# A change to a kernel

A Trainium2 kernel in raw Bass for eight cores. Each change is traced through the code before it is run; then its result is given, and at the end why.

## The inputs

From the reference program:

~~~python
D_MODEL = 1024
BATCH = 1
SEQ = 128
DEPTH = 2
DEC_BATCH = 1
DEC_SEQ = 512
PAST_LEN = 256
GRID_W = 64
HEAD_DIM = 64
RET_HEADS = 4
RWKV_HEADS = 8
MLSTM_HEADS = 4
RET_W = RET_HEADS * HEAD_DIM
RWKV_W = RWKV_HEADS * HEAD_DIM
MLSTM_W = MLSTM_HEADS * HEAD_DIM
MIX_W = RET_W + RWKV_W + MLSTM_W
RWKV_DECAY_RANK = 64
RWKV_A_RANK = 64
RWKV_GATE_RANK = 128
MLSTM_GATES = 2 * 2 * MLSTM_HEADS
RET_IN = 4 * RET_W
RWKV_IN = 3 * RWKV_W + RWKV_DECAY_RANK + RWKV_A_RANK + RWKV_GATE_RANK
MLSTM_IN = 4 * MLSTM_W + MLSTM_GATES
IN_COLS = RET_IN + RWKV_IN + MLSTM_IN
CHUNK = 128
ROPE_BASE = 10000.0
PEER_HEADS = 8
PEER_NKEYS = 128
PEER_EXPERTS = PEER_NKEYS * PEER_NKEYS
PEER_QDIM = 256
PEER_HALF = PEER_QDIM // 2
PEER_TOPK = 16
PEER_BLOCK = 128
DEEPNORM_ALPHA = (2 * DEPTH) ** 0.25
DEEPNORM_BETA = (8 * DEPTH) ** -0.25
LN_EPS = 1e-5
kernel_name = 'hybrid_ret_rwkv7_mlstm_peer_dit_step'
~~~

The reference program's inputs, by name, type and shape, before any split over the cores:

~~~text
x_prompt: float32 [1, 128, 1024]
x_sample: float32 [1, 512, 1024]
c: float32 [1, 1024]
state_ret: float32 [1, 2, 2, 4, 64, 64]
state_rwkv: float32 [1, 2, 2, 8, 64, 64]
state_mlstm_c: float32 [1, 2, 2, 4, 64, 64]
state_mlstm_n: float32 [1, 2, 2, 4, 64]
state_mlstm_m: float32 [1, 2, 2, 4]
c_ctx: float32 [1024]
w_mod: float32 [2, 1024, 6144]
b_mod: float32 [2, 6144]
w_in: float32 [2, 1024, 3856]
w_out: float32 [2, 1024, 1024]
ret_decay: float32 [2, 2, 4]
ret_gn: float32 [2, 2, 256]
rwkv_mu: float32 [2, 1792]
rwkv_w0: float32 [2, 2, 512]
rwkv_w_up: float32 [2, 2, 64, 512]
rwkv_a0: float32 [2, 2, 512]
rwkv_a_up: float32 [2, 2, 64, 512]
rwkv_g_up: float32 [2, 128, 512]
rwkv_kk: float32 [2, 512]
rwkv_ka: float32 [2, 512]
rwkv_rk: float32 [2, 512]
rwkv_gn: float32 [2, 2, 512]
mlstm_conv: float32 [2, 3, 512]
mlstm_gate_bias: float32 [2, 2, 2, 4]
mlstm_gn: float32 [2, 2, 256]
ln1: float32 [2, 2, 1024]
ln2: float32 [2, 2, 1024]
peer_wq: float32 [2, 1024, 2048]
peer_keys: float32 [2, 8, 2, 128, 128]
peer_u: float32 [2, 16384, 1024]
peer_v: float32 [2, 16384, 1024]
~~~

## The kernel

This version passes the check below. Parts that the changes do not touch are left out, as marked.

~~~python
from contextlib import ExitStack
import concourse.bass as bass
from concourse import mybir
P = 128
D_MODEL = 1024
KC = D_MODEL // P
NT = 4
TOK = NT * P
CORES = 8
LAT_CORES = 6
PRE_CORES = CORES - LAT_CORES
OWN_TILES = NT // 2
HALF_CORES = LAT_CORES // 2
HALF = OWN_TILES * P
LAT_ROWS = -(-HALF // HALF_CORES)
PRE_ROWS = P // PRE_CORES
OWN = 88
DEPTH = 2
# ... lines 19 to 23 left out
EXPERTS = P * P
# ... lines 25 to 31 left out
DENSE = NT - 1
TD = DENSE * P
NBATCH = TD // NB
GRP = 4
NGRP = P // GRP
NPRM = 46
AHEAD = GRP - 1
HID = GRP - 1
EXP_AFTER = (9, 17, 26)
# ... lines 41 to 50 stand in the diff
U32 = mybir.dt.uint32
F32R = mybir.dt.float32r
ALU = mybir.AluOpType
ACT = mybir.ActivationFunctionType
AX = mybir.AxisListType.X
ds = bass.ds
def tile(nc, ctx, name, shape, dt=F32):
    return ctx.enter_context(nc.sbuf_tensor(f"{name}_{nc.next_id()}", shape, dt))
class Chain:
    def __init__(self, eng, sem, before=0):
        self.eng, self.sem, self.before, self.n = eng, sem, before, 0
    def inc(self, ins):
        self.n += 1
        ins.then_inc(self.sem, 1)
    def sync(self):
        self.eng.wait_ge(self.sem, self.before + self.n)
    def __call__(self, ins):
        self.inc(ins)
        self.sync()
class Phase:
# ... lines 71 to 79 left out
    def sb(self, name, shape, dt=F32):
        return tile(self.nc, self.ctx, name, shape, dt)
# ... lines 82 to 96 left out
            def _(sp):
                for to, given in loads:
                    sp.dma_start(to, given).then_inc(ph.sem("loaded"), 16)
                sp.wait_ge(ph.sem("loaded"), 16 * len(loads))
        ph.meet()
def build(nc, D):
    with ExitStack() as ctx:
        def sb(name, shape, dt=F32):
            return tile(nc, ctx, name, shape, dt)
        PS = ctx.enter_context(nc.psum_tensor("PS", [P, 8, 512], F32))
        ident = sb("ident", [P, P])
# ... lines 108 to 116 left out
        row_loaded = [ctx.enter_context(nc.semaphore(f"row{b}_loaded")) for b in range(BUFS_DENSE + BUFS_OWN)]
# ... lines 118 to 120 left out
        for layer in range(DEPTH):
            last = layer == DEPTH - 1
            src = X if layer else D["x"]
            with ExitStack() as mixer:
                def mb(name, shape, dt=F32):
                    return tile(nc, mixer, name, shape, dt)
                B = {"chan": mb("chan", [P, CT, COLS]),
# ... lines 128 to 130 left out
                    hh, hl = tile(nc, part, "h_hi", [P, KC, TOK], F32R), tile(nc, part, "h_lo", [P, KC, TOK], F32R)
# ... lines 132 to 137 left out
                B["Y"] = mb("Y", [P, NT, D_MODEL])
# ... lines 139 to 146 left out
            with ExitStack() as ex:
                def eb(name, shape, dt=F32):
                    return tile(nc, ex, name, shape, dt)
                if last:
                    hrow = eb("hrow", [P, D_MODEL])
                    picks = eb("picks", [P, 3, P])
                    with nc.sbuf_tensor("h3T", [P, KC, P], F32) as h3T:
                        normalise(nc, XOWN, h3T, modT, 16, PS, ident, 1)
# ... lines 155 to 161 stand in the diff
                    picks = eb("picks", [P, 3, P])
                    hh, hl = eb("hh", [P, KC, TOK], F32R), eb("hl", [P, KC, TOK], F32R)
                    with nc.sbuf_tensor("h2T", [P, KC, TOK], F32) as h2T:
                        normalise(nc, X, h2T, modT, 16, PS, ident, NT, hh, hl)
                        token_rows(nc, h2T, DENSE, hrow, PS, ident)
                    with nc.sbuf_tensor("slots", [P, 3, TD], F32) as slots:
                        route(nc, D, layer, hh, hl, PS, ident, NT, picks, slots)
                    ffn = eb("ffn", [P, NT, D_MODEL])
                    experts(nc, D, layer, hh, hl, ffn, hrow, picks, row_loaded[:BUFS_DENSE], PS)
                    finish(nc, D, layer, ffn, X, X, grow, PS, ones, NT, (modT, scond, ident))
MOD_W = 2 * D_MODEL
# ... lines 173 to 181 left out
        mm = pe.matmul(PS[0:1, bank + c, :], scond[:, n % KC, :], wm[:, n % 3, c * 512:(c + 1) * 512], start=(n % KC == 0), stop=False)
# ... lines 183 to 200 left out
        mm = pe.transpose(PS[:, 4, j:j + 1], M["mrow"][:, j * P:(j + 1) * P], ident[0:1, 0:1])
# ... lines 202 to 206 left out
def keep_columns(dve, S, cols, modT, first):
# ... lines 208 to 210 left out
    scale = modT[:, first + 8:first + 16]
    dve.tensor_scalar(scale, scale, 1.0, None, ALU.add).then_inc(S("mod_ready"), 1)
    dve.wait_ge(S("mod_ready"), 2)
def normalise(nc, X, hT, modT, first, PS, ident, nt, hi=None, lo=None, columns=None):
    with Phase(nc, "x_loaded stats_ready var_ready root_ready inv_ready norm_ready turned cols_act cols_dve hi_ready lo_ready " + ("cond_loaded silu_ready " + MOD_COLUMNS if columns else "")) as ph:
        S = ph.sem
# ... lines 217 to 226 left out
        def turned(t, k):
# ... lines 228 to 231 left out
        with nc.Block() as block:
            @block.sync
            def _(sp):
                if columns:
                    sp.dma_start(cond[:], D["cond"]).then_inc(S("cond_loaded"), 16)
                    load_columns(sp, S, D, 0, M)
                else:
                    load_rows(sp)
            @block.vector
            def _(dve):
# ... lines 242 to 253 left out
                def norm(t):
                    if t >= 2:
                        dve.wait_ge(S("turned"), t - 1)
                    dve.tensor_scalar(xn[:, t % 2, :], x[:, t, :], mv[:, t, 0:1], rs[:, 1, t:t + 1], ALU.subtract, ALU.mult).then_inc(S("norm_ready"), 1)
# ... lines 258 to 280 left out
            def _(act):
# ... lines 282 to 287 left out
                for t in range(nt):
                    act.wait_ge(S("turned"), t + 1)
                    for k in range(HALF_K):
                        act.activation(hT[:, k, cols(t)], turned(t, k), ACT.Identity,
                                       scale=modT[:, first + 8 + k:first + 9 + k], bias=modT[:, first + k:first + k + 1]).then_inc(S("cols_act"), 1)
# ... lines 293 to 298 left out
            def _(pe):
                if columns:
                    pe.wait_ge(S("silu_ready"), 1)
                    make_columns(pe, S, PS, scond, ident, ones, M)
                    pe.wait_ge(S("mod_ready"), 2)
                for t in range(nt):
                    pe.wait_ge(S("norm_ready"), t + 1)
                    for k in range(KC):
                        mm = pe.transpose(turned(t, k), xn[:, t % 2, k * P:(k + 1) * P], ident[:])
                    mm.then_inc(S("turned"), 1)
        ph.meet()
def project_in(nc, D, layer, hh, hl, B, edge, PS):
    chan, tokm, prm = B["chan"], B["tokm"], B["prm"]
    NCH, TW = len(TOKEN_PARTS), max(w for _, w, _ in TOKEN_PARTS)
    own = layer == DEPTH - 1
# ... lines 314 to 322 left out
    with Phase(nc, "prm_loaded pads_zero wa_loaded wb_loaded ta_loaded tb_loaded hi_ready split acc_ready acc_read tacc_ready tacc_read edge_cut") as ph:
        S = ph.sem
# ... lines 325 to 330 left out
        with nc.Block() as block:
# ... lines 332 to 398 left out
            def _(dve):
# ... lines 400 to 409 left out
                second = chan[:, :, P + 1:P + 2]
# ... lines 411 to 414 left out
def prepare(nc, D, layer, B, modT, scond, grow, PS, ident, ones):
    chan, tokm, prm, kkn, gates = B["chan"], B["tokm"], B["prm"], B["kkn"], B["gates"]
    with Phase(nc, "c_loaded shifted conv_ready silu_done low_done key_ready square_ready sums_ready root_ready z_ready ln_ready "
                   "bias_loaded w0_loaded w1_loaded w2_loaded w_used rows_ready rows_kept cols_ready mod_ready dve_step act_step") as ph:
        S = ph.sem
# ... lines 420 to 435 left out
        with nc.Block() as block:
            @block.sync
            def _(sp):
                for to, given in loads:
                    sp.dma_start(to, given).then_inc(S("c_loaded"), 16)
                sp.dma_start(bmod[:], D["b_mod"][layer][0:1, MOD_W:3 * MOD_W]).then_inc(S("bias_loaded"), 16)
                load_mod(sp, S, D, layer, wm, (1, 2))
# ... lines 443 to 486 left out
            def _(act):
# ... lines 488 to 496 left out
                for part in range(2):
                    act.wait_ge(S("rows_ready"), part + 1)
                    rows = PS[0:1, 4 * part:4 * part + 4, :].rearrange("p b n -> p (b n)")
# ... lines 500 to 527 left out
def rwkv(nc, D, layer, B, keep, PS, ident, ones):
    with ExitStack() as ctx:
        W = {n: tile(nc, ctx, "r_" + n, s) for n, s in {
            "tri": [P, 2, 257],
            "strict": [P, 2, P], "near": [P, 2, P],
            "incl": [P, 2, P], "strictT": [P, 2, P],
            "lvl": [P, 4, P],
            "lora": [P, 2, 512],
# ... lines 536 to 546 left out
        with Phase(nc, "loaded zeroed") as ph:
            with nc.Block() as block:
                @block.sync
                def _(sp):
                    for to, given in loads:
                        sp.dma_start(to, given).then_inc(ph.sem("loaded"), 16)
                    sp.wait_ge(ph.sem("loaded"), 16 * len(loads))
                @block.gpsimd
                def _(pool):
                    zeroed = [B["Y"], B["rwkv_hist"], B["la_hist"], B["m_hist"]]
                    for part in zeroed:
                        pool.memset(part[:], 0.0).then_inc(ph.sem("zeroed"), 1)
                    pool.wait_ge(ph.sem("zeroed"), len(zeroed))
# ... lines 560 to 568 left out
def rwkv_tiles(nc, B, W, PS, ident, ones, keep, slots):
# ... lines 570 to 576 left out
    with Phase(nc, "dve_step " + " ".join(f"{n}{d}" for n in names.split() for d in range(2))) as ph:
        def S(name, d):
            return ph.sem(f"{name}{d}")
# ... lines 580 to 585 left out
        with nc.Block() as block:
            @block.scalar
            def _(act):
                def minus_rhs(half, d):
                    act.wait_ge(S("rh_ready", d), half + 1)
                    act.activation(W["L"][d][:, 0:2, :].rearrange("p j (x n) -> p x j n", x=2), parity(d, 0, HD), ACT.Copy,
                                   scale=-1.0).then_inc(S("rhn_ready", d), 1)
# ... lines 593 to 650 left out
            def _(dve):
                ch = Chain(dve, ph.sem("dve_step"))
                def start_state(d, js):
                    kept = keep[:, ds(steps[d], 1), way[d]]
# ... lines 655 to 679 left out
                for half in range(2):
                    for d in range(2):
                        E, G = W["E"][d], W["G"][d]
# ... lines 683 to 688 left out
                    for d in range(2):
                        L, E, ET = W["L"][d], W["E"][d], W["ET"][d]
# ... lines 691 to 736 left out
            def _(pool):
                for half in range(2):
                    for k, out in enumerate(("E", "ET", "E")):
                        for d in range(2):
                            last = (S("pow_ready", d), 3 * half + 3), (S("zp_ready", d), 3 * half + 3), (S("merge_ready", d), 6 * half + 1)
                            pool.wait_ge(*last[k])
                            pool.tensor_tensor(W[out][d][:], W["L"][d][:], bc(W["lvl"][:, k + 1, :], 1, 4), ALU.mult).then_inc(S("lm_ready", d), 1)
            @block.tensor
            def _(pe):
# ... lines 746 to 760 left out
                def step_out(half, d):
                    KR, G, s0, vt, L = (W[n][d] for n in ("KR", "G", "s0", "vt", "L"))
# ... lines 763 to 804 left out
                for half in range(2):
# ... lines 806 to 822 left out
                    for k in range(4):
                        for d in range(2):
                            E, ET, Z = (W[n][d] for n in ("E", "ET", "Z"))
# ... lines 826 to 877 left out
        def sb(name, shape, dt=F32):
            return tile(nc, ctx, name, shape, dt)
        W = {n: sb("l_" + n, s) for n, s in {
            "cum": [P, 2, P], "negm": [P, 2, P], "dist": [P, 2, P], "pos": [P, 2, 3],
            "rdec": [P, 8], "wret": [P, 2, 4, P], "fret": [P, 2, 3, 4],
            "state": [P, 2, 4, HD + 1],
            "m": [P, 2, 4]}.items()}
# ... lines 885 to 898 left out
                def _(pool):
                    for d in range(2):
                        pool.memset(W["va"][d][:], 1.0).then_inc(S("zeroed"), 1)
                    pool.wait_ge(S("zeroed"), 2)
                @block.sync
                def _(sp):
                    for to, given in loads:
                        sp.dma_start(to, given).then_inc(S("loaded"), 16)
                    sp.wait_ge(S("loaded"), 16 * len(loads))
                @block.scalar
                def _(act):
                    act.wait_ge(S("loaded"), 16 * len(loads))
                    act.activation(W["rdec"][:], W["rdec"][:], ACT.Exp).then_inc(S("lg_ready"), 1)
                    act.wait_ge(S("dist_ready"), 1)
                    act.activation(W["wret"][:], W["wret"][:], ACT.Exp).then_inc(S("w_ready"), 1)
                    act.activation(W["fret"][:], W["fret"][:], ACT.Exp).then_inc(S("w_ready"), 1)
                    act.wait_ge(S("w_ready"), 2)
# ... lines 916 to 950 left out
        S = ph.sem
        with nc.Block() as block:
            @block.gpsimd
            def _(pool):
                for d in dirs:
                    for i, c0 in enumerate((512, ML_V)):
                        pool.tensor_copy(W["va"][d][:, 4 * i:4 * i + 4, 0:HD], tokm[:, ds(tiles[d], 1), c0:c0 + 256].rearrange("p a (h n) -> p (a h) n", h=4)).then_inc(S("v_ready"), 1)
# ... lines 958 to 996 left out
                    dve.tensor_tensor(diag[:], bc(ident[:], 1, 4), bc(c[:], 2, P), ALU.mult).then_inc(S("diag_ready"), 1)
# ... lines 998 to 1096 left out
def mix_out(nc, D, layer, B, src, dst, grow, PS, ident, ones, sel=None, own_idx=None, own_loaded=None):
# ... lines 1098 to 1100 left out
    own = sel is not None
    nt = OWN_TILES if own else NT
    outs, ys = (1, nt) if own else (nt, 2)
    with Phase(nc, SEMS) as ph:
        S = ph.sem
        W = {n: ph.sb("m_" + n, s) for n, s in {
            "wo": [P, KC, D_MODEL], "gup": [P, 512], "gn": [P, 2, D_MODEL], "ln": [P, 2, D_MODEL], "hsel": [P, 2],
            "gb": [P, D_MODEL], "x": [P, D_MODEL], "y": [P, ys, D_MODEL], "sq": [P, D_MODEL], "T": [P, KC, P],
            "rk": [P, 4, P], "sil": [P, 256], "og": [P, 256], "bon": [P, 8],
            "mean": [P, 16], "var": [P, 2, 16], "st": [P, 2, 6], "mv": [P, 2, 4]}.items()}
# ... lines 1111 to 1113 left out
        with nc.Block() as block:
# ... lines 1115 to 1158 left out
            def _(act):
# ... lines 1160 to 1173 left out
                def second(t):
# ... lines 1175 to 1187 left out
            def _(pe):
# ... lines 1189 to 1199 left out
                def turn(t):
# ... lines 1201 to 1203 left out
                    for k in range(KC):
                        turned, cols = PS[:, 6 + k // 4, (k % 4) * P:(k % 4 + 1) * P], slice(k * P, (k + 1) * P)
# ... lines 1206 to 1236 left out
            def _(dve):
# ... lines 1238 to 1265 left out
                def second(t):
# ... lines 1267 to 1292 left out
def route(nc, D, layer, hh, hl, PS, ident, nt, picks, slots=None):
    with ExitStack() as ctx:
        iota = tile(nc, ctx, "iota", [P, P])
        with ExitStack() as c2:
# ... lines 1297 to 1301 left out
            with Phase(nc, "e_ready exp_ready slots_ready slots_kept turned dve_step u0_loaded u1_loaded uhi_ready u_split h_ready gelu_ready "
                           "ahead0_stored ahead1_stored ahead2_stored ahead3_stored") as ph:
                K = {n: ph.sb("k_" + n, s, dt) for n, s, dt in (
# ... lines 1305 to 1315 left out
def queries_own(nc, D, layer, hT, scores, iota, PS):
    BUFS = 4
    with Phase(nc, "k_loaded acc_ready q_ready s_ready s_read " + " ".join(f"w{b}_loaded" for b in range(BUFS))) as ph:
        S = ph.sem
# ... lines 1320 to 1324 left out
            def _(sp):
                for g in range(16):
                    if g >= BUFS:
                        sp.wait_ge(S("acc_ready"), g - BUFS + 1)
                    sp.dma_start(wt[:, g % BUFS], D["wq"][layer, g]).then_inc(S(f"w{g % BUFS}_loaded"), 16)
                    if g == 0:
                        sp.dma_start(keys[:], D["keys"][layer]).then_inc(S("k_loaded"), 16)
                        sp.dma_start(iota[:], D["c_iota"]).then_inc(S("k_loaded"), 16)
# ... lines 1333 to 1369 left out
        S = ph.sem
# ... lines 1371 to 1377 left out
            def _(sp):
                sp.dma_start(keys[:], D["keys"][layer]).then_inc(S("k_loaded"), 16)
                sp.dma_start(iota[:], D["c_iota"]).then_inc(S("k_loaded"), 16)
                for i in range(0, 8):
                    for b in range(2):
                        sp.wait_ge(S("split"), i * 2 + b + 1)
                        sp.dma_start(wt[:, b], D["wq"][layer, i * 2 + b]).then_inc(S(WL[b]), 16)
# ... lines 1385 to 1415 left out
            def _(pool):
                pool.sem_inc(S("split"), 2)
                for i in range(0, 8):
                    for b in range(2):
                        pool.wait_ge(S("hi_ready"), i * 2 + b + 1)
                        pool.tensor_tensor(wl[:, b], wt[:, b], wh[:, b].bitcast(F32), ALU.subtract).then_inc(S("split"), 1)
            @block.scalar
            def _(act):
                for i in range(0, 8):
                    for b in range(2):
                        act.wait_ge(S(WL[b]), i * 16 + 16)
                        act.wait_ge(S("acc_ready"), i * 2 + b + 1)
                        act.activation(wh[:, b], wt[:, b], ACT.Copy).then_inc(S("hi_ready"), 1)
# ... lines 1429 to 1450 left out
def top_pairs(nc, D, ph, K, scores, slots, picks, iota, PS, ident, nt, ahead):
    S = ph.sem
    NEG = -3.0e38
    with nc.Block() as block:
# ... lines 1455 to 1471 left out
        def _(pool):
            for h in range(NGRP if ahead else 0):
                pool.wait_ge(S("uhi_ready"), h + 1)
                pool.tensor_tensor(K["ul"][:, h % 2].rearrange("p k n -> p (k n)"), K["u"][:, h % 2, :],
                                   K["uh"][:, h % 2].rearrange("p k n -> p (k n)").bitcast(F32), ALU.subtract).then_inc(S("u_split"), 1)
# ... lines 1477 to 1502 left out
        def _(dve):
# ... lines 1504 to 1525 left out
            def best(t):
# ... lines 1527 to 1537 left out
                ch.inc(dve.tensor_scalar(K["hi"][:], K["ti"][:], 3, None, ALU.logical_shift_right))
                ch(dve.tensor_scalar(K["lo"][:], K["ti"][:], 2, None, ALU.logical_shift_right))
                dve.tensor_tensor(tv[:], tv[:], bc(K["max"][:], 2, TOPK), ALU.subtract).then_inc(S("e_ready"), 1)
                at, row, start = K["at"][:], K["row"][:], K["start"][:]
                ch.inc(dve.tensor_copy(row, K["hi"][:]))
                ch(dve.tensor_copy(start, K["lo"][:]))
# ... lines 1544 to 1563 left out
                    ch(dve.tensor_tensor(K["one"][:], bc(hl[:, x].rearrange("p h k -> p (h k)"), 2, TOPK), bc(iota[:, 0:TOPK], 1, P), ALU.is_equal))
                    ch(dve.tensor_tensor(one4, one4, bc(i2[:, :, x, :], 2, TOPK), ALU.mult))
                    ch(dve.tensor_reduce(sl[:, x, :], K["one"][:], AX, ALU.add))
                dve.wait_ge(S("exp_ready"), t + 1)
                ch(dve.tensor_reduce(K["sum"][:], tv[:], AX, ALU.add))
                ch(dve.reciprocal(K["sum"][:], K["sum"][:]))
                dve.tensor_tensor(sl[:, 2, :].rearrange("p (h k) -> p h k", h=8), tv[:], bc(K["sum"][:], 2, TOPK), ALU.mult).then_inc(S("slots_ready"), 1)
# ... lines 1571 to 1604 left out
def spread(nc, D, slots, iota, PS):
    OCT = 8
    SLOTS = 4
    SETS = NB // OCT
    QB = NB // 4
    with Phase(nc, "cur_ready eq_ready a_ready b_ready w_ready w_read s0_stored s1_stored") as ph:
        S = ph.sem
        cur = ph.sb("cur", [P, 2, 3, NB])
        A, Bh = ph.sb("A", [P, SLOTS, OCT, P]), ph.sb("Bh", [P, SLOTS, OCT, P])
        Wt = ph.sb("Wt", [P, 2, P, NB])
        with nc.Block() as block:
            @block.scalar
            def _(act):
                for b in range(2):
                    act.sem_inc(S(f"s{b}_stored"), 16)
                def load(n, b):
                    act.activation(cur[:, b], slots[:, :, ds(n * NB, NB)], ACT.Copy).then_inc(S("cur_ready"), 1)
                def evacuate(i, b):
                    act.wait_ge(S(f"s{b}_stored"), i * 16 + 16)
                    for q in range(QB):
                        act.wait_ge(S("w_ready"), i * 2 * QB + b * QB + q + 2 * SLOTS + 1)
                        act.activation(Wt[:, b, :, 4 * q:4 * q + 4], PS[:, q % 8, :].rearrange("p (t e) -> p e t", t=4), ACT.Copy).then_inc(S("w_read"), 1)
# ... lines 1627 to 1636 left out
            def _(dve):
                dve.sem_inc(S("w_ready"), 2 * SLOTS)
                for i in range(0, NBATCH // 2):
                    for b in range(2):
                        dve.wait_ge(S("cur_ready"), i * 2 + b + 1)
                        for n in range(SETS):
                            s = (b * SETS + n) % SLOTS
                            rows = slice(n * OCT, (n + 1) * OCT)
                            dve.wait_ge(S("w_ready"), i * 2 * QB + b * QB + 2 * n + 2)
                            dve.tensor_tensor(A[:, s], bc(cur[:, b, 0, rows], 2, P), bc(iota[:], 1, OCT), ALU.is_equal).then_inc(S("eq_ready"), 1)
                            dve.tensor_tensor(Bh[:, s], bc(cur[:, b, 1, rows], 2, P), bc(iota[:], 1, OCT), ALU.is_equal).then_inc(S("b_ready"), 1)
            @block.gpsimd
            def _(pool):
                for i in range(0, NBATCH // 2):
                    for b in range(2):
                        for n in range(SETS):
                            s = (b * SETS + n) % SLOTS
                            pool.wait_ge(S("eq_ready"), i * 2 * SETS + b * SETS + n + 1)
                            pool.tensor_tensor(A[:, s], A[:, s], bc(cur[:, b, 2, n * OCT:(n + 1) * OCT], 2, P), ALU.mult).then_inc(S("a_ready"), 1)
# ... lines 1656 to 1671 left out
            def _(sp):
                for i in range(0, NBATCH // 2):
                    for b in range(2):
                        sp.wait_ge(S("w_read"), i * 2 * QB + (b + 1) * QB + 8)
                        sp.dma_start(D["wts"][i * 2 + b], Wt[:, b]).then_inc(S(f"s{b}_stored"), 16)
                for b in range(2):
                    sp.wait_ge(S(f"s{b}_stored"), 16 * (NBATCH // 2) + 16)
        ph.meet()
def experts(nc, D, layer, hh, hl, ffn, hrow, picks, row_loaded, PS):
    UB = 3
    SEMS = ("u0_loaded u1_loaded u2_loaded v0_loaded v1_loaded v2_loaded v3_loaded g_loaded a0_loaded a1_loaded uhi_ready u_split vhi_ready v_split v_last_split h_ready gelu_ready "
            "wf_ready whi_ready w_split o_ready o_read dve_step ")
    with Phase(nc, SEMS + GATHERED) as ph:
        S = ph.sem
        u = ph.sb("u", [P, UB, KC * P])
        uh, ul = ph.sb("uh", [P, 2, KC, P], F32R), ph.sb("ul", [P, 2, KC, P], F32R)
        v = ph.sb("v", [P, GRP, D_MODEL])
        vh, vl = ph.sb("vh", [P, GRP, D_MODEL], F32R), ph.sb("vl", [P, GRP, D_MODEL], F32R)
        g = ph.sb("g", [P, NBATCH, GRP, NB])
# ... lines 1691 to 1700 stand in the diff
        def tile_of(h):
            return h // HID * GRP + h % HID
        with nc.Block() as block:
            @block.sync
            def _(sp):
                for i in range(NGRP):
                    for e in range(GRP):
                        if e < HID:
# ... lines 1709 to 1717 left out
                        sp.dma_start(v[:, e, :], pv[:, t, :]).then_inc(S(f"v{e}_loaded"), 16)
# ... lines 1719 to 1724 left out
            def _(pe):
                def hidden(h):
                    pe.wait_ge(S("u_split"), h + 1)
                    if h >= 2:
                        pe.wait_ge(S("gelu_ready"), h - 1)
# ... lines 1730 to 1754 left out
            def _(act):
                def u_hi(h):
# ... lines 1757 to 1759 left out
                    act.activation(uh[:, h % 2].rearrange("p k n -> p (k n)"), u[:, h % UB, :], ACT.Copy).then_inc(S("uhi_ready"), 1)
                def step(i, e):
                    t, h = i * GRP + e, i * HID + e
                    if e < HID:
# ... lines 1764 to 1768 left out
                        act.activation(ge[:, h % 2, :], PS[:, h % 2, 0:TD], ACT.Gelu).then_inc(S("gelu_ready"), 1)
# ... lines 1770 to 1774 left out
                    act.activation(vh[:, e, :], v[:, e, :], ACT.Copy).then_inc(S("vhi_ready"), 1)
                    act.wait_ge(S("wf_ready"), t + 1)
                    act.activation(wh[:, e, :], wf[:, e % 2, :], ACT.Copy).then_inc(S("whi_ready"), 1)
# ... lines 1778 to 1782 left out
            def _(pool):
                pool.memset(ffn[:, 0:DENSE, :], 0.0).then_inc(S("o_read"), 1)
                for acc in (W["out"], W["sum"][:]):
                    pool.memset(acc, 0.0).then_inc(S("acc_zero"), 1)
                pool.wait_ge(S("index_ready"), 1)
                for n in range(ROWS):
                    fetch_row(pool, S, D, W, n)
                for i in range(NGRP):
                    for e in range(LAST):
                        pool.wait_ge(S("vhi_ready"), i * GRP + e + 1)
                        pool.tensor_tensor(vl[:, e, :], v[:, e, :], vh[:, e, :].bitcast(F32), ALU.subtract).then_inc(S("v_split"), 1)
# ... lines 1794 to 1797 left out
            def _(dve):
                def u_lo(h):
                    dve.wait_ge(S("uhi_ready"), h + 1)
                    b = h % 2
                    dve.tensor_tensor(ul[:, b].rearrange("p k n -> p (k n)"), u[:, h % UB, :], uh[:, b].rearrange("p k n -> p (k n)").bitcast(F32),
                                      ALU.subtract).then_inc(S("u_split"), 1)
                def add_outputs(i):
                    dve.wait_ge(S("o_read"), i * OT + 1)
                    row = i * ROWS
                    for o in range(OT):
# ... lines 1808 to 1810 left out
                        row = upto
                        dve.wait_ge(S("o_ready"), i * OT + o + 1)
                        acc = ffn[:, o // 2, (o % 2) * 512:(o % 2 + 1) * 512]
                        dve.tensor_tensor(acc, acc, PS[:, 4 + o % 4, :], ALU.add).then_inc(S("o_read"), 1)
                def step(i, e):
# ... lines 1816 to 1820 left out
                    if e < HID:
                        dve.wait_ge(S("gelu_ready"), h + 1)
# ... lines 1823 to 1825 left out
                        act = ga[:, i % 2, :]
                    dve.wait_ge(S("g_loaded"), i * 16 + 16)
                    if t >= 2:
                        dve.wait_ge(S("w_split"), t - 1)
                    dve.tensor_tensor(wf[:, e % 2, :].rearrange("p (n t) -> p n t", t=NB), act.rearrange("p (n t) -> p n t", t=NB),
                                      g[:, :, e, :], ALU.mult).then_inc(S("wf_ready"), 1)
                    if e == LAST:
                        dve.wait_ge(S("vhi_ready"), t + 1)
# ... lines 1834 to 1846 stand in the diff
    with Phase(nc, "turned kept") as ph:
        S = ph.sem
        with nc.Block() as block:
            @block.tensor
            def _(pe):
                for k in range(KC):
                    mm = pe.transpose(PS[:, k // 4, (k % 4) * P:(k % 4 + 1) * P], hT[:, k, t * P:(t + 1) * P], ident[:])
                mm.then_inc(S("turned"), 1)
            @block.scalar
            def _(act):
                act.wait_ge(S("turned"), 1)
                act.activation(hrow[:], PS[:, 0:2, :].rearrange("p b n -> p (b n)"), ACT.Copy).then_inc(S("kept"), 1)
# ... lines 1859 to 1958 stand in the diff
        S = ph.sem
        W = {n: ph.sb("f_" + n, s) for n, s in {"x": [P, nt, D_MODEL], "ln": [P, 2, D_MODEL], "st": [P, 2, 6], "mv": [P, nt, 4],
                                                 "gb": [P, D_MODEL]}.items()}
        if following:
            modT, scond, ident = following
            M = mod_tiles(ph)
        with nc.Block() as block:
            @block.sync
            def _(sp):
                for t in range(nt):
                    sp.dma_start(W["x"][:, t, :], src[t]).then_inc(S("x_loaded"), 16)
                sp.dma_start(W["ln"][:], row_bc(D["ln2"], layer)).then_inc(S("w_loaded"), 16)
                if following:
                    load_columns(sp, S, D, layer + 1, M)
            @block.tensor
            def _(pe):
                for i in range(2):
                    mm = pe.matmul(PS[:, 6 + i, :], ones[0:1, :], grow[:, 1, i * 512:(i + 1) * 512], start=True, stop=True)
                mm.then_inc(S("gb_made"), 1)
                if following:
                    make_columns(pe, S, PS, scond, ident, ones, M)
            @block.scalar
            def _(act):
                act.wait_ge(S("gb_made"), 1)
                act.activation(W["gb"][:], PS[:, 6:8, :].rearrange("p b n -> p (b n)"), ACT.Copy).then_inc(S("gbs_ready"), 1)
                for t in range(nt):
                    act.wait_ge(S("var_ready"), t + 1)
                    act.activation(W["mv"][:, t, 2:3], W["mv"][:, t, 2:3], ACT.Sqrt).then_inc(S("root_ready"), 1)
                for t in range(nt):
                    act.wait_ge(S("row_ready"), t + 1)
                    act.dma_start(dst[t], ffn[:, t, :]).then_inc(S("stored"), 16)
                act.wait_ge(S("stored"), 16 * nt)
            @block.gpsimd
            def _(pool):
                for t in range(nt):
                    pool.wait_ge(S("gbs_ready"), 1)
                    pool.tensor_tensor(ffn[:, t, :], ffn[:, t, :], W["gb"][:], ALU.mult).then_inc(S("scaled"), 1)
                pool.wait_ge(S("w_loaded"), 16)
                for t in range(nt):
                    pool.wait_ge(S("norm_ready"), t + 1)
                    pool.tensor_tensor(ffn[:, t, :], ffn[:, t, :], W["ln"][:, 0, :], ALU.mult).then_inc(S("gain_done"), 1)
                    pool.wait_ge(S("gain_done"), t + 1)
                    pool.tensor_tensor(ffn[:, t, :], ffn[:, t, :], W["ln"][:, 1, :], ALU.add).then_inc(S("row_ready"), 1)
            @block.vector
            def _(dve):
                ch = Chain(dve, S("dve_step"))
                dve.wait_ge(S("x_loaded"), 16 * nt)
                for t in range(nt):
                    dve.wait_ge(S("scaled"), t + 1)
                    ch(dve.scalar_tensor_tensor(ffn[:, t, :], W["x"][:, t, :], ALPHA, ffn[:, t, :], ALU.mult, ALU.add))
                    norm_rows(dve, S, ch, ffn[:, t, :], W["st"], W["mv"][:, t], t)
                if following:
                    turn_rows(dve, S, PS, modT, M)
# ... lines 2012 to 2040 left out
def core_constants(np, core):
# ... lines 2042 to 2044 left out
    own = own_rows(np, core)
# ... lines 2046 to 2059 left out
def core_layouts(np, I, core):
    L = DEPTH
    latent = core < LAT_CORES
    A = {}
# ... lines 2064 to 2072 left out
    def turned(a):
# ... lines 2074 to 2076 left out
    rw, ret, mc, mn, mm = [turned(a) for a in state]
# ... lines 2078 to 2084 left out
    A["prm"] = np.concatenate([
        cols(I["rwkv_mu"], 14), turned(I["rwkv_a0"]).reshape(L, 2, 4, P).transpose(0, 3, 1, 2).reshape(L, P, 8),
        cols(I["rwkv_kk"], 4), cols(I["rwkv_ka"], 4), cols(I["rwkv_rk"], 4),
        turned(I["mlstm_conv"]).reshape(L, 3, 4, P).transpose(0, 3, 2, 1).reshape(L, P, 12)], -1)
    A["gbias"] = np.repeat(turned(I["mlstm_gate_bias"]).reshape(L, 1, 16), P, 1)
    A["lora"] = turned(np.concatenate([I["rwkv_w_up"], I["rwkv_a_up"]], 2)).transpose(0, 2, 1, 3)
    A["w0"] = turned(I["rwkv_w0"]).reshape(L, 1, 2, 512)
    A["ret_decay"] = turned(I["ret_decay"]).reshape(L, 8)
    return {n: np.ascontiguousarray(a) for n, a in A.items()}
def layouts(np, I):
    L = DEPTH
    A = {}
    A["b_mod"] = I["b_mod"].reshape(L, 1, -1)
    A["w_mod"] = I["w_mod"]
    w = I["w_in"].reshape(L, KC, P, -1)
    ch = np.concatenate([w[..., 1024:2816], w[..., 2816:3328]], -1).reshape(L, KC, P, CT, P)
    A["w_ch"] = ch.transpose(0, 3, 2, 1, 4)
    A["w_out"] = I["w_out"]
    A["g_up"] = I["rwkv_g_up"]
    A["gn"] = np.concatenate([I["ret_gn"], I["rwkv_gn"], I["mlstm_gn"]], -1)
    A["ln1"], A["ln2"] = I["ln1"], I["ln2"]
# ... lines 2106 to 2113 stand in the diff
def kernel(**inputs):
    import numpy as np
    import concourse.bacc as bacc
    from concourse.bass_utils import run_bass_kernel_spmd as run
    I = {n: np.asarray(a) for n, a in inputs.items()}
    shared = {**layouts(np, I), **constants(np)}
    maps = [{**shared, **core_layouts(np, I, core), **core_constants(np, core)} for core in range(CORES)]
    nc = bacc.Bacc("TRN2", target_bir_lowering=False, num_devices=CORES)
    D = {n: nc.dram_tensor(n, a.shape, U32 if n == "c_own" else F32, kind="ExternalInput").ap() for n, a in maps[0].items()}
# ... lines 2123 to 2126 left out
    own = [out[c]["y"][0, :min(LAT_ROWS, HALF - c % HALF_CORES * LAT_ROWS)] for c in range(LAT_CORES)]
    latent = np.concatenate([*own[:HALF_CORES], np.concatenate(own[HALF_CORES:])[::-1]])
    prompt = np.concatenate([out[LAT_CORES + c]["y"][0, :PRE_ROWS] for c in range(PRE_CORES)])
# ... lines 2130 to 2142 left out
~~~

## The check

Each version is built for the chip and then run in the instruction-level simulator with its race detector on. The run must end, and the outputs must be finite and agree with the reference within bounds. A version can fail by a data race, a semaphore race, a deadlock, NaN or inf, wrong values, a read of memory that it has not written, or a refusal by the build. The simulator fills memory that was never written with NaN and refuses most reads of bytes that still belong to an earlier tile.

## Change 1, to the kernel above

~~~diff
--- before.py
+++ after.py
@@ -41,10 +41,9 @@
 TURN_AFTER = (17, 27)
 CAND_ROWS = ((0, 0, 1, 16), (16, 1, 4, 8), (40, 4, 8, 4), (56, 8, 16, 1))
 CANDS = 64
-PE_EVERY = 4
 HALF_K = KC // 2
 BUFS_DENSE = 8
-BUFS_OWN = 16
+BUFS_OWN = 14
 EPS = 1e-5
 ALPHA = (2 * DEPTH) ** 0.25
 F32 = mybir.dt.float32
@@ -155,7 +154,7 @@
                         token_rows(nc, h3T, 0, hrow, PS, ident)
                         route(nc, D, layer, h3T, None, PS, ident, 1, picks)
                     ffn = eb("ffn", [P, 1, D_MODEL])
-                    gathered(nc, D, layer, hrow, picks, ffn[:, 0, :], row_loaded[BUFS_DENSE:], PS, ident)
+                    gathered(nc, D, hrow, picks, ffn[:, 0, :], row_loaded[BUFS_DENSE:], PS, ident)
                     finish(nc, D, layer, ffn, XOWN, D["y"], grow, PS, ones, 1, None)
                 else:
                     hrow = eb("hrow", [P, D_MODEL])
@@ -1691,10 +1690,10 @@
         ge, wf = ph.sb("ge", [P, 2, TD]), ph.sb("wf", [P, 2, TD])
         ga = ph.sb("ga", [P, 2, TD])
         wh, wl = ph.sb("wh", [P, GRP, TD], F32R), ph.sb("wl", [P, GRP, TD], F32R)
-        W = gather_tiles(ph, hrow, picks, ffn[:, DENSE, :], P, row_loaded, 2 * P)
+        W = gather_tiles(ph, hrow, picks, ffn[:, DENSE, :], row_loaded)
         ROWS = 2 * P // NGRP
         ut, wts = D["ut"], D["wts"]
-        pv = D["pv"].rearrange("(l a e) n -> l a e n", l=DEPTH, a=P)[layer]
+        pv = D["pv"].rearrange("(a e) n -> a e n", a=P)
         OT = 2 * DENSE
         NHID = NGRP * HID
         LAST = GRP - 1
@@ -1834,13 +1833,13 @@
                         dve.tensor_tensor(vl[:, e, :], v[:, e, :], vh[:, e, :].bitcast(F32), ALU.subtract).then_inc(S("v_last_split"), 1)
                     dve.wait_ge(S("whi_ready"), t + 1)
                     dve.tensor_tensor(wl[:, e, :], wf[:, e % 2, :], wh[:, e, :].bitcast(F32), ALU.subtract).then_inc(S("w_split"), 1)
-                expert_numbers(dve, S, Chain(dve, S("dve_step")), W, layer)
+                expert_numbers(dve, S, Chain(dve, S("dve_step")), W)
                 u_lo(0)
                 for i in range(NGRP):
                     for e in range(GRP):
                         step(i, e)
                 add_outputs(NGRP - 1)
-                join_sums(dve, S, W, PS)
+                join_sums(dve, S, W)
                 dve.wait_ge(S("o_read"), NGRP * OT + 1)
         ph.meet()
 def token_rows(nc, hT, t, hrow, PS, ident):
@@ -1859,100 +1858,128 @@
                 act.wait_ge(S("kept"), 1)
         ph.meet()
 GATHERED = "index_ready dots dots_gelu weight_ready added acc_zero "
-def gather_tiles(ph, hrow, picks, out, rows, row_loaded, pe_every):
+def gather_tiles(ph, hrow, picks, out, row_loaded):
     bufs = len(row_loaded)
     W = {n: ph.sb("x_" + n, [P, P]) for n in ("number", "dot", "weight")}
     W |= {"index": ph.sb("x_index", [P, P], U32), "ring": ph.sb("x_ring", [P, bufs, D_MODEL]), "sum": ph.sb("x_sum", [P, D_MODEL])}
-    W |= {"hrow": hrow, "picks": picks, "out": out, "rows": slice(0, rows), "bufs": bufs, "row_loaded": row_loaded, "pe_every": pe_every}
+    W |= {"hrow": hrow, "picks": picks, "out": out, "bufs": bufs, "row_loaded": row_loaded}
     return W
 def fetch_row(pool, S, D, W, n):
     b, free = n % W["bufs"], n - W["bufs"] + 1
     if free > 0:
         pool.wait_ge(S("dots"), min(free, P))
     if free > P:
-        by_pe = (free - P) // W["pe_every"]
-        pool.wait_ge(S("added"), free - P - by_pe)
-        if by_pe:
-            pool.wait_ge(S("pe_added"), by_pe)
-    where = bass.IndirectOffsetOnAxis(W["index"][W["rows"], n % P:n % P + 1], 0)
-    pool.indirect_dma_start(W["ring"][W["rows"], b, :], None, D["pu" if n < P else "pv"], where).then_inc(W["row_loaded"][b], 16)
-def expert_numbers(dve, S, ch, W, layer):
+        pool.wait_ge(S("added"), free - P)
+    where = bass.IndirectOffsetOnAxis(W["index"][:, n % P:n % P + 1], 0)
+    pool.indirect_dma_start(W["ring"][:, b, :], None, D["pu" if n < P else "pv"], where).then_inc(W["row_loaded"][b], 16)
+def expert_numbers(dve, S, ch, W):
     ch(dve.memset(W["dot"][:], 0.0))
     ch(dve.scalar_tensor_tensor(W["number"][:], W["picks"][:, 0, :], float(P), W["picks"][:, 1, :], ALU.mult, ALU.add))
-    ch(dve.tensor_scalar(W["number"][:], W["number"][:], float(layer * EXPERTS), None, ALU.add))
     dve.tensor_copy(W["index"][:], W["number"][:]).then_inc(S("index_ready"), 1)
 def dot_gelu(act, S, W):
     act.wait_ge(S("dots"), P)
     act.activation(W["dot"][:], W["dot"][:], ACT.Gelu).then_inc(S("dots_gelu"), 1)
-def of_pe(W, s):
-    return s % W["pe_every"] == W["pe_every"] - 1
 def use_row(dve, S, W, n):
-    r, b = W["rows"], n % W["bufs"]
-    row = W["ring"][r, b, :]
+    b = n % W["bufs"]
+    row = W["ring"][:, b, :]
     if n == P:
         dve.wait_ge(S("dots_gelu"), 1)
         dve.tensor_tensor(W["weight"][:], W["dot"][:], W["picks"][:, 2, :], ALU.mult).then_inc(S("weight_ready"), 1)
         dve.wait_ge(S("weight_ready"), 1)
         dve.wait_ge(S("acc_zero"), 2)
-    if n >= P and of_pe(W, n - P):
-        return
     dve.wait_ge(W["row_loaded"][b], 16 * (n // W["bufs"] + 1))
     if n < P:
-        dve.tensor_tensor_reduce(row, row, W["hrow"][r, :], 1.0, 0.0, ALU.mult, ALU.add, W["dot"][r, n:n + 1]).then_inc(S("dots"), 1)
+        dve.tensor_tensor_reduce(row, row, W["hrow"][:], 1.0, 0.0, ALU.mult, ALU.add, W["dot"][:, n:n + 1]).then_inc(S("dots"), 1)
     else:
         s = n - P
-        before = s - s // W["pe_every"]
-        acc = (W["out"], W["sum"])[before % 2][r]
-        if before >= 2:
-            dve.wait_ge(S("added"), before - 1)
-        dve.scalar_tensor_tensor(acc, row, W["weight"][r, s:s + 1], acc, ALU.mult, ALU.add).then_inc(S("added"), 1)
-def join_sums(dve, S, W, PS):
-    r, own = W["rows"], P - P // W["pe_every"]
-    dve.wait_ge(S("added"), own)
-    dve.tensor_tensor(W["out"][r], W["out"][r], W["sum"][r, :], ALU.add).then_inc(S("added"), 1)
-    dve.wait_ge(S("added"), own + 1)
-    if own < P:
-        dve.wait_ge(S("pe_added"), P - own)
-        dve.tensor_tensor(W["out"][r], W["out"][r], PS[r, 0:2, :].rearrange("p b n -> p (b n)"), ALU.add).then_inc(S("added"), 1)
-        dve.wait_ge(S("added"), own + 2)
-def gathered(nc, D, layer, hrow, picks, out, row_loaded, PS, ident):
-    with Phase(nc, GATHERED + "dve_step diag_ready pe_added") as ph:
+        acc = (W["out"], W["sum"][:])[s % 2]
+        if s >= 2:
+            dve.wait_ge(S("added"), s - 1)
+        dve.scalar_tensor_tensor(acc, row, W["weight"][:, s:s + 1], acc, ALU.mult, ALU.add).then_inc(S("added"), 1)
+def join_sums(dve, S, W):
+    dve.wait_ge(S("added"), P)
+    dve.tensor_tensor(W["out"], W["out"], W["sum"][:], ALU.add).then_inc(S("added"), 1)
+    dve.wait_ge(S("added"), P + 1)
+def gathered(nc, D, hrow, picks, out, row_loaded, PS, ident):
+    BUFS = len(row_loaded)
+    with Phase(nc, "turned kept index_ready zeroed h_hi h_lo one_ready told dots gelu_ready weight_ready added") as ph:
         S = ph.sem
-        W = gather_tiles(ph, hrow, picks, out, OWN, row_loaded, PE_EVERY)
-        diag = ph.sb("x_diag", [P, 2, OWN])
-        r = W["rows"]
-        turns = [s for s in range(P) if of_pe(W, s)]
+        number, index = ph.sb("x_number", [P, P]), ph.sb("x_index", [P, P], U32)
+        second, gate = ph.sb("x_second", [P, P]), ph.sb("x_gate", [P, P])
+        ring = ph.sb("x_ring", [P, BUFS, 2 * D_MODEL])
+        hi, lo = ph.sb("x_hi", [P, D_MODEL], F32R), ph.sb("x_lo", [P, D_MODEL], F32R)
+        one = ph.sb("x_one", [P, P], F32R)
+        dot, act_of = ph.sb("x_dot", [P, OWN]), ph.sb("x_act", [P, OWN])
+        spot = ph.sb("x_spot", [P, 2, 2 * OWN])
+        told = lambda n: PS[:, 2 * (n % 2):2 * (n % 2) + 2, :].rearrange("p b n -> p (b n)")
+        sums = PS[0:OWN, 4:6, :]
+        u_row = lambda n: ring[:, n % BUFS, 0:D_MODEL]
+        v_row = lambda n, c: ring[:, n % BUFS, D_MODEL + c * 512:D_MODEL + (c + 1) * 512]
         with nc.Block() as block:
             @block.gpsimd
             def _(pool):
-                for acc in (out, W["sum"][:]):
-                    pool.memset(acc, 0.0).then_inc(S("acc_zero"), 1)
-                pool.wait_ge(S("index_ready"), 1)
-                for n in range(2 * P):
-                    fetch_row(pool, S, D, W, n)
+                pool.memset(spot[:], 0.0).then_inc(S("zeroed"), 1)
+                pool.wait_ge(S("index_ready"), 2)
+                for n in range(OWN):
+                    if n >= BUFS:
+                        pool.wait_ge(S("added"), n - BUFS + 1)
+                    pool.indirect_dma_start(ring[:, n % BUFS, :], None, D["puv"], bass.IndirectOffsetOnAxis(index[:, n:n + 1], 0)).then_inc(row_loaded[n % BUFS], 16)
+            @block.tensor
+            def _(pe):
+                def tell(n):
+                    if n >= 2:
+                        pe.wait_ge(S("dots"), n - 1)
+                    for c in range(2):
+                        for i, half in enumerate((hi, lo)):
+                            mm = pe.matmul(PS[:, 2 * (n % 2) + c, :], one[:, n:n + 1].to_broadcast([P, P]), half[:, c * 512:(c + 1) * 512],
+                                           start=(i == 0), stop=(i == 1))
+                    mm.then_inc(S("told"), 1)
+                for i in range(3):
+                    mm = pe.transpose(PS[:, 5 + i, 0:P], picks[:, i, :], ident[:])
+                mm.then_inc(S("turned"), 1)
+                pe.wait_ge(S("one_ready"), 1)
+                pe.wait_ge(S("h_lo"), 1)
+                tell(0)
+                tell(1)
+                for n in range(OWN):
+                    if n + 2 < OWN:
+                        tell(n + 2)
+                    pe.wait_ge(S("weight_ready"), n + 1)
+                    pe.wait_ge(row_loaded[n % BUFS], 16 * (n // BUFS + 1))
+                    for c in range(2):
+                        mm = pe.matmul(sums[:, c, :], spot[:, n % 2, OWN - n:2 * OWN - n], v_row(n, c), start=(n == 0), stop=(n == OWN - 1))
+                    mm.then_inc(S("added"), 1)
             @block.vector
             def _(dve):
-                expert_numbers(dve, S, Chain(dve, S("dve_step")), W, layer)
-                for n in range(2 * P):
-                    use_row(dve, S, W, n)
-                join_sums(dve, S, W, PS)
+                dve.wait_ge(S("kept"), 1)
+                dve.scalar_tensor_tensor(number[:], PS[:, 5, 0:P], float(P), second[:], ALU.mult, ALU.add).then_inc(S("index_ready"), 1)
+                dve.wait_ge(S("index_ready"), 1)
+                dve.tensor_copy(index[:], number[:]).then_inc(S("index_ready"), 1)
+                dve.wait_ge(S("h_hi"), 1)
+                dve.tensor_tensor(lo[:], hrow[:], hi[:].bitcast(F32), ALU.subtract).then_inc(S("h_lo"), 1)
+                for n in range(OWN):
+                    dve.wait_ge(S("told"), n + 1)
+                    dve.wait_ge(row_loaded[n % BUFS], 16 * (n // BUFS + 1))
+                    dve.tensor_tensor_reduce(u_row(n), u_row(n), told(n), 1.0, 0.0, ALU.mult, ALU.add, dot[:, n:n + 1]).then_inc(S("dots"), 1)
+                dve.wait_ge(S("added"), OWN)
+                dve.tensor_copy(out[0:OWN], sums.rearrange("p b n -> p (b n)")).then_inc(S("dots"), 1)
+                dve.wait_ge(S("dots"), OWN + 1)
             @block.scalar
             def _(act):
-                dot_gelu(act, S, W)
-                act.wait_ge(S("weight_ready"), 1)
-                for i, s in enumerate(turns):
-                    if i >= 2:
-                        act.wait_ge(S("pe_added"), i - 1)
-                    act.activation(diag[r, i % 2, :], ident[r, r], ACT.Copy, scale=W["weight"][r, s:s + 1]).then_inc(S("diag_ready"), 1)
-            @block.tensor
-            def _(pe):
-                for i, s in enumerate(turns):
-                    b = (P + s) % W["bufs"]
-                    pe.wait_ge(W["row_loaded"][b], 16 * ((P + s) // W["bufs"] + 1))
-                    pe.wait_ge(S("diag_ready"), i + 1)
-                    for c in range(2):
-                        mm = pe.matmul(PS[r, c, :], diag[r, i % 2, :], W["ring"][r, b, c * 512:(c + 1) * 512], start=(i == 0), stop=(i == len(turns) - 1))
-                    mm.then_inc(S("pe_added"), 1)
+                act.activation(hi[:], hrow[:], ACT.Copy).then_inc(S("h_hi"), 1)
+                act.activation(one[:], ident[:], ACT.Copy).then_inc(S("one_ready"), 1)
+                act.wait_ge(S("turned"), 1)
+                act.activation(second[:], PS[:, 6, 0:P], ACT.Copy).then_inc(S("kept"), 1)
+                act.activation(gate[:], PS[:, 7, 0:P], ACT.Copy).then_inc(S("kept"), 1)
+                act.wait_ge(S("kept"), 2)
+                act.wait_ge(S("zeroed"), 1)
+                for n in range(OWN):
+                    act.wait_ge(S("dots"), n + 1)
+                    act.activation(act_of[:, n:n + 1], dot[:, n:n + 1], ACT.Gelu).then_inc(S("gelu_ready"), 1)
+                    act.wait_ge(S("gelu_ready"), n + 1)
+                    if n >= 2:
+                        act.wait_ge(S("added"), n - 1)
+                    act.activation(spot[:, n % 2, OWN:OWN + 1], act_of[:, n:n + 1], ACT.Copy, scale=gate[:, n:n + 1]).then_inc(S("weight_ready"), 1)
         ph.meet()
 def finish(nc, D, layer, ffn, src, dst, grow, PS, ones, nt, following):
     with Phase(nc, "x_loaded w_loaded gb_made gbs_ready scaled var_ready root_ready norm_ready gain_done row_ready stored dve_step " + (MOD_COLUMNS if following else "")) as ph:
@@ -2106,8 +2133,8 @@
     A["wq"] = I["peer_wq"].reshape(L, KC, P, 16, P).transpose(0, 3, 2, 1, 4)
     A["keys"] = I["peer_keys"].reshape(L, 16, P, P).transpose(0, 3, 1, 2)
     A["ut"] = I["peer_u"][0].reshape(P, NGRP, GRP, KC, P).transpose(1, 4, 2, 3, 0)
-    A["pu"] = I["peer_u"].reshape(L * EXPERTS, D_MODEL)
-    A["pv"] = I["peer_v"].reshape(L * EXPERTS, D_MODEL)
+    A["pu"], A["pv"] = I["peer_u"][0], I["peer_v"][0]
+    A["puv"] = np.concatenate([I["peer_u"][1], I["peer_v"][1]], -1)
     return {n: np.ascontiguousarray(a) for n, a in A.items()}
 OUTS = {"y": (1, P, D_MODEL), "o_rwkv": (DEPTH, P, NT, 2, 4, HD), "o_la": (DEPTH, P, NT, 2, 4, HD + 1), "o_m": (DEPTH, NT, 2, 4)}
 SCRATCH = {"x_work": (NT, P, D_MODEL), "x_own": (1, P, D_MODEL), "wts": (NBATCH, P, P, NB), "ahead": (NGRP, P, TD)}
~~~

### Trace

1. Hunks in order.
 - Constants: `PE_EVERY` goes; `BUFS_OWN` 16 to 14, so 22 `row_loaded` semaphores.
 - Last-layer call: `gathered` loses `layer`; `ffn` stays `eb("ffn", [P, 1, D_MODEL])`.
 - `experts`: `gather_tiles` loses rows and pe_every; `pv` is viewed as `(a e) n`.
 - `expert_numbers`, `join_sums`: fewer arguments, no layer offset.
 - Helpers: the `rows` slice and PE share are removed.
 - `gathered` is rewritten: a `puv` ring [P,14,2048], `told` in PSUM banks 0-3, sums in banks 4-5, transposes in banks 5-7, and `spot`, `one`, `hi`, `lo`; semaphores turned, kept, zeroed, told, dots, weight_ready, added.
 - Host: `pu` and `pv` become layer 0 only, and `puv` holds layer 1.

2. Dense helpers. `experts` runs only at layer 0, where the old offset was `layer * EXPERTS` = 0, so the tables `I["peer_u"][0]` and `["peer_v"][0]` match. The old call had pe_every 2P = 256, so `of_pe` was never true for s<128 and `before` = s. The new `s % 2` and `added >= s - 1` are identical. In `fetch_row`, the old by_pe was (free-128)//256 = 0. `join_sums` had own = 128, hence waits 128 and 129, as now. Unchanged.

3. Space in `gathered`. The ring is 14*2048*4 = 114,688 bytes. `hi` and `lo` add 8,192; number, index, second, gate and one add 2,560; dot and act_of 704; spot 1,408. With hrow 4,096, picks 1,536 and ffn 4,096 the sum is about 137,280 bytes, against roughly 208 KiB usable. The persistent tiles are partly unseen, but the margin exceeds 70 KiB.

4. Start of `gathered`. PE transposes picks 0, 1 and 2 into banks 5, 6 and 7 and increments `turned`. ACT copies bank 6 to `second` (kept 1) and bank 7 to `gate` (kept 2). DVE waits kept>=1, then reads bank 5 while ACT may read bank 7: different banks, and PE then writes only banks 0-3. Number = picks0*128 + picks1, slot on partition and token on column. DVE waits index_ready 1 before casting, and Pool waits 2. Does PE overwrite bank 5 too early? The first sum matmul waits weight_ready>=1, which follows dots>=1, which DVE issues after waiting for the number op. Ordered.

5. Broadcast of h. `one[:, n:n+1].to_broadcast([P, P])` is a stationary operand whose columns are all unit vector n, so every output partition gets row n of hi+lo. PE waits one_ready 1 and h_lo 1; h_lo follows h_hi. Each bank gets one group, start at i=0 and stop at i=1. n=0 uses banks 0,1; n=1 uses banks 2,3; n=2 returns to 0,1 after dots>=1; n=87 waits dots>=86, meaning rows 0..85 read. The DVE operand pair is one SBUF, one PSUM, within the one-PSUM-input rule of the Trainium skill's PSUM page.

6. Deadlock question. PE at n=0 runs tell(2), waiting dots>=1; dot 0 needs told>=1 and row 0, both available. It then waits weight_ready>=1, which ACT gives after gelu. At n=40, tell(42) waits dots>=41, needing told>=41, and 42 tells are already issued. At n=86 and 87 no tell remains. The cycle never closes.

7. Ring reuse. Pool at n=14 waits added>=1, whose matmul 0 followed weight_ready 1, dots 1 and both row waits. Slot 0 is therefore free of the DVE in-place write and the PE read. At n=87 (slot 3) the wait is added>=74, the end of row 73, also slot 3; the row wait is 16*7=112. One DMA per semaphore is in flight. The last-layer semaphores `row_loaded[8:]` are separate from the dense ones, so they start at zero.

8. `spot`. Pool zeroes both buffers and ACT waits zeroed>=1. The nonzero column is 88; the slice [88-n, 176-n) puts it at output row n, and for n=87 the slice is 1..88. ACT rewriting buffer n%2 waits added>=n-1, the matmul of n-2. Sums start at n=0 and stop at n=87 in banks 4 and 5, on partitions 0..87. PE writes 4-5 while DVE reads 0-3; no shared bank. The final DVE copy waits added>=88.

9. Could NaN spread through the broadcast, which contracts over all 128 rows of `hrow`? Rows 88..127 come from XOWN through `normalise`. Its writer in `mix_out` is left out; `finish` already read all of XOWN in the passing kernel, which suggests they are written. No fault is shown there.

10. Removed code. The old Pool block had `for acc in (out, W["sum"][:]): pool.memset(acc, 0.0)`, covering all 128 partitions of `out`. The new Pool block only has `pool.memset(spot[:], 0.0)`. The only write to `out` is now `dve.tensor_copy(out[0:OWN], sums...)`, which is partitions 0..87. Who writes `ffn` partitions 88..127? `ffn` is allocated immediately before the call, and the next line after it is `finish(nc, D, layer, ffn, XOWN, ...)`. No line between writes them.

11. Does `finish` restrict partitions? Its first use is `pool.tensor_tensor(ffn[:, t, :], ffn[:, t, :], W["gb"][:], ALU.mult)`, with t=0 and all 128 partitions. It reads 40 partitions x 4,096 bytes that this tensor never received; they hold either NaN fill or bytes left from an earlier tile at the same addresses. The simulator refuses the latter, and the former is a read of unwritten memory. The host keeps at most 86 rows of a latent core and 64 of a prompt core, so values there would be discarded, but the read itself still happens on every core.

12. Weighing. The handshakes, PSUM banks and indices of the new `gathered` close. The lost memset of `out` is certain on every schedule and is met at the first Pool instruction on `ffn` in the last `finish`. The same bytes would give NaN in `y` rows 88..127 only if the read were let through, so that comes second. The forecast is a failure by reading memory that was never written for this tile.

Verdict before the run: it reads memory that it has not written, or goes out of bounds (chance of passing: 9 in 100).

### Result

The version read memory that it had not written, or went out of bounds.

~~~text
RuntimeError: Attempt to read data for sbuf tensor ffn_25511 (id: 413) accessed memory that's potentially conflicting with
  - h3T (line 152, 
~~~

## Trying a fix

Steps 10 and 11 found this fault: `ffn_25511` (id 413) is the last layer's `ffn`, whose partitions 88 to 127 go unwritten before `finish` reads them. The cut message names `h3T` (line 152), an earlier tile. The repair restores the lost memset of `out`, ordered before DVE's copy.

~~~diff
--- before.py
+++ after.py
@@ -1920,4 +1920,5 @@
             def _(pool):
                 pool.memset(spot[:], 0.0).then_inc(S("zeroed"), 1)
+                pool.memset(out, 0.0).then_inc(S("zeroed"), 1)
                 pool.wait_ge(S("index_ready"), 2)
                 for n in range(OWN):
@@ -1963,4 +1964,5 @@
                     dve.tensor_tensor_reduce(u_row(n), u_row(n), told(n), 1.0, 0.0, ALU.mult, ALU.add, dot[:, n:n + 1]).then_inc(S("dots"), 1)
                 dve.wait_ge(S("added"), OWN)
+                dve.wait_ge(S("zeroed"), 2)
                 dve.tensor_copy(out[0:OWN], sums.rearrange("p b n -> p (b n)")).then_inc(S("dots"), 1)
                 dve.wait_ge(S("dots"), OWN + 1)
@@ -1973,5 +1975,5 @@
                 act.activation(gate[:], PS[:, 7, 0:P], ACT.Copy).then_inc(S("kept"), 1)
                 act.wait_ge(S("kept"), 2)
-                act.wait_ge(S("zeroed"), 1)
+                act.wait_ge(S("zeroed"), 2)
                 for n in range(OWN):
                     act.wait_ge(S("dots"), n + 1)
~~~

The memset writes all 128 partitions of `out`, and both waits on `zeroed` ask for its full count of 2, so DVE's copy into partitions 0 to 87 comes later and partitions 88 to 127 stay zero for `finish`, as in the passing kernel. No tile or semaphore is added. The remaining risk is a second fault behind this one, in the final phase or in the values of the new sums; the handshakes recount cleanly, so a pass is likely. Chance of passing: 87 in 100.

The patched version passed the check.

The run confirms that with `out` written in full the last `finish` reads only bytes of its own tile; the patched version was not run on a chip. The patch cures the fault. ACT's wait of 2 holds its first `spot` write behind the memset of `out`, more order than `spot` needs; it also puts the memset before DVE's copy through `added`. No other printed place needs mending.

## Why change 1 failed

The deciding rule is the check's own: most reads of bytes that still belong to an earlier tile are refused, this one among them. Before the change the full-width memset of `out` in `gathered`, one of the two counted by `acc_zero`, kept it for every partition of `out`.

On a chip the stale rows would be harmless by the printed code: `finish` works row by row with `following` None, and every row that the host keeps is below 88.

The trace in hindsight. Steps 10 and 11 decided it. Recounts agree: 128 - 88 = 40 partitions, 137,280 bytes, ring wait 87 - 14 + 1 = 74, row wait 16*7 = 112. Of step 11's two possibilities, the result settles on bytes of an earlier tile, not NaN fill. Step 9 rested on the left-out writer of `XOWN`; the patched version passes with `hrow` unchanged, so that doubt closes for the simulator. Step 3's unseen persistent tiles are likewise no obstacle to the build.

To carry over. When a rewrite removes a full-width memset of an accumulator and leaves a result copy over fewer partitions, compare the partitions written with those the next phase reads, even if the host discards the extra rows.
